# A change to a kernel

A Trainium2 kernel in raw Bass. Each change is traced through the code before it is run; then its result is given, and at the end why.

## The inputs

From the reference program:

~~~python
D_MODEL = 2048
BATCH = 1
SEQ = 256
DEPTH = 1
N_MIXERS = 2
N_META = 16
CONV_WIDTH = 31
HEAD_DIM = 64
N_HEADS = D_MODEL // HEAD_DIM
N_KV_HEADS = N_HEADS // 8
GROUP = N_HEADS // N_KV_HEADS
WINDOW = 128
BLOCK = 128
N_BUCKETS = 32
MAX_DISTANCE = 128
D_FF = ((8 * D_MODEL + 3 * 256 - 1) // (3 * 256)) * 256
QKV_WIDTH = (N_HEADS + 2 * N_KV_HEADS) * HEAD_DIM
RMS_EPS = 1e-6
LN_EPS = 1e-5
NEG_INF = -1e30
CHUNK = 64
FOX_HEADS = 8
FOX_HEAD_DIM = 128
FOX_WIDTH = FOX_HEADS * FOX_HEAD_DIM
Q_BLOCK = 128
FORGET_BIAS_INIT = 3.0
POOL_WINDOWS = (2, 4, 8, 16)
POOL_GROUPS = len(POOL_WINDOWS)
POOL_WIDTH = 1024
POOL_GROUP_DIM = POOL_WIDTH // POOL_GROUPS
N_BRANCHES = 2
IN_SPLITS = (
    FOX_WIDTH,
    2 * FOX_WIDTH,
    3 * FOX_WIDTH,
    3 * FOX_WIDTH + FOX_HEADS,
    3 * FOX_WIDTH + FOX_HEADS + POOL_WIDTH,
)
IN_COLS = 3 * FOX_WIDTH + FOX_HEADS + POOL_WIDTH + N_BRANCHES * D_MODEL
PEER_HEADS = 8
PEER_KEYS = 128
PEER_EXPERTS = PEER_KEYS * PEER_KEYS
def setup_inputs(seed=0):
    out = dict(first_inputs(seed))
    for name, value in second_inputs(seed + 1).items():
        if name != "x":
            out[name + "_2"] = value
    return out
def setup_inputs(seed=0):
    import zlib
    import numpy as np
    out = dict(_drawn_inputs(seed))
    spreads = {}
    factors = {'norm_ffn_post': 3.568,
     'norm1_g_2': 5.072,
     'q_norm_g_2': 8.0,
     'k_norm_g_2': 22.011,
     'pool_scale_2': 17.574,
     'norm2_g_2': 30.344}
    for name, (base, spread) in spreads.items():
        noise = np.random.default_rng([zlib.crc32(name.encode()), seed]).standard_normal(out[name].shape)
        drawn = base * np.exp(spread * noise) if base else spread * noise
        out[name] = jnp.asarray(drawn.astype(out[name].dtype))
    for name, factor in factors.items():
        out[name] = (out[name] * factor).astype(out[name].dtype)
    return out
~~~

## The kernel

This version passes the check below. Parts that the changes do not touch are left out, as marked.

~~~python
from contextlib import ExitStack, contextmanager
import numpy as np
import concourse.bass as bass
from concourse import mybir
D = 2048
T, META = 256, 16
TT = T // 128
KT = D // 128
L = META + T
FF = 5632
TAPS = 31
HEADS, HD = 8, 128
# ... lines 13 to 15 left out
PH, TOPK, NKEYS = 8, 16, 128
SLOTS = PH * TOPK
DENSE = 40
# ... lines 19 to 31 left out
COLUMNS = [("g_mix", KT), ("b_a", KT), ("b_g", KT), ("w_dw", KT * TAPS), ("b_dw", KT), ("ln_g", KT),
           ("ln_b", KT), ("g_q", 1), ("g_k", 1), ("pool_scale", 8)]
COL = {}
for _name, _n in COLUMNS:
# ... lines 36 to 43 stand in the diff
    out.update({f"full{b}": k for b, k in full.items()})
    out.update({f"empty{b}": k for b, k in empty.items()})
    if "used" in out:
        out["split"] = out["hi"] = out["used"]
        out["quad"] = out["used"] // 4
    return out
# ... lines 50 to 57 stand in the diff
    "ln": per_round(root=1, ln=7, silu=7, silu_hi=4, act=4, full=each((0, 1)), empty=each((0, 1))),
    "w_out": per_round(used=4, full={0: 1}, empty=each((0, 1))),
    "post": per_round(ssq=2, ms=2, root=2, rstd=1, xn=8, res=8, evac=8, full=each(BANKS8), empty=each(BANKS8)),
    "ffn": per_round(used=12, gate=4, hf=4, hhi=4, hlo=4, full={**each((0, 2, 4, 6), 2), **each((1, 3, 5))}, empty=each(BANKS8, 2)),
    "qk": per_round(used=4, full=each((0, 1, 2)), empty=each(range(4))),
    "forget": per_round(z_step=2, z_ln=1, logf=1, full=each((6, 7)), empty=each((6, 7))),
    "head_sums": per_round(qsq=4, root=1, rs=1, full={5: 1}, empty={5: 1}),
    "head_scales": per_round(full=each((6, 7), 4), empty=each((6, 7), 4)),
    "v": per_round(used=4, full={4: 1}, empty=each((4, 5))),
    "cum": per_round(lfb=1, full={6: 1}, empty={6: 1}),
# ... lines 68 to 84 left out
SHRINK = 2.0 ** -16
# ... lines 86 to 130 left out
    def after(self, key, k):
        base = self.base.get(key, 0)
        assert isinstance(base, int) or self.low.get(key, 0) + k > 0, (key, k)
        return base + k
# ... lines 135 to 154 left out
def two_layers(nc, stream, dense_u, taps, columns, x, meta, b_out, g_mix_post, g_ffn, g_ffn_post, g_norm1, g_norm2, w_forget,
# ... lines 156 to 158 left out
    K, Q = 1024, 32
    at = (nc.sbuf_base + 63) // 64 * 64
    names = set()
    def place(name, shape, offset, dt=f32):
        assert name not in names
        names.add(name)
        return nc.alloc_sbuf_tensor_at(name, shape, dt, offset=offset)
# ... lines 166 to 171 left out
    cols = keep("s_cols", [128, NCOLS])
    before_ident = at
    ident = keep("s_ident", [128, 128])
    before_ones = at
    ones = keep("s_ones", [128, 128])
# ... lines 177 to 182 left out
    stat = keep("s_stat", [128, 16])
# ... lines 184 to 191 left out
    xres = keep("s_xres", [128, TT, D])
    ring0 = at
    raw = [keep(f"s_raw{i}", [128, 2048]) for i in range(4)]
    w_hi = [keep(f"s_w_hi{i}", [128, 2048], f32r) for i in range(2)]
    w_lo = [keep(f"s_w_lo{i}", [128, 2048], f32r) for i in range(2)]
    a_both = keep("s_a", [128, 2, KT, L], f32r)
    a_hi, a_lo = a_both[:, 0], a_both[:, 1]
# ... lines 199 to 205 stand in the diff
    cvg = place("s_cvg", [128, 4, CVG], S + 0)
    cacc = place("s_cacc", [128, 2, T], S + 4864)
    sig = place("s_sig", [128, 4, L], S + 6912)
    tap_blocks = [place(f"s_tap_blocks{i}", [128, 4, STEPS, Q], S + at_k * K) for i, at_k in enumerate((11, 75))]
    turned = [place(f"s_turned{i}", [128, 4, SPAN], S + 66 * K + i * 4544) for i in range(2)]
    shift = place("s_shift", [128, T], S + 15 * K)
    cvo = place("s_cvo", [128, KT, T], S + 16 * K)
    sq = place("s_sq", [128, KT, T], S + 32 * K)
    mean = place("s_mean", [128, T], S + 48 * K)
    rstd = place("s_rstd", [128, T], S + 49 * K)
# ... lines 216 to 258 left out
    NE = len(panel_early)
    score = place("s_score", [128, TT * PH, 2 * NKEYS], S + 16 * K)
    NU, NV, NW, NH, BATCH, LAG = 5, 7, 4, 4, 4, 4
# ... lines 262 to 317 left out
    put_by = nc.dram_tensor("put_by", (2, 128, D), f32, kind="Internal").ap()
    with ExitStack() as ctx:
        bank = [ctx.enter_context(nc.psum_tensor(f"bank{b}", [128, 512], f32)) for b in range(8)]
        def sem(name):
            return ctx.enter_context(nc.semaphore(name))
# ... lines 323 to 329 stand in the diff
        dve_passed = sem("dve_passed")
# ... lines 331 to 337 stand in the diff
        const_ready, stat_clear = sem("const_ready"), sem("stat_clear")
        evac_hi = sem("evac_hi")
        ssq_ready = sem("ssq_ready")
# ... lines 341 to 348 stand in the diff
        taps_loaded = [sem(f"taps_loaded{i}") for i in range(2)]
        taps_used, tile_turned = sem("taps_used"), sem("tile_turned")
        sample_full, shift_ready, square_ready = sem("sample_full"), sem("shift_ready"), sem("square_ready")
# ... lines 352 to 384 left out
        def four_tiles(b):
            return bank[b][:, :].rearrange("p (a t) -> p a t", a=4)
        block = ctx.enter_context(nc.Block())
# ... lines 388 to 396 stand in the diff
            with sp.Fori(1, NPANELS // 4) as q:
                for s in range(4):
                    sp.wait_ge(panel_used, q * 4 + (s - 4 + 1 + 1))
                    sp.dma_start(raw[s][:, :], panels[bass.ds(q, 1), s].rearrange("a p n -> (a p) n"))\
                        .then_inc(raw_loaded[s], 16)
            for d in range(NE, 2 * DENSE):
                if d == DENSE:
                    sp.wait_ge(panel_used, NPANELS + 1 + DENSE)
                    sp.wait_ge(one_key_used, 4)
                    sp.dma_start(xn_late[:, :], put_by[0]).then_inc(xn_back, 16)
                    sp.wait_ge(one_key_used, 8)
                    sp.dma_start(xres_late[:, :], put_by[1]).then_inc(xres_back, 16)
                if DENSE <= d < DENSE + 2:
                    sp.wait_ge(one_key_used, 12 + 4 * (d - DENSE))
                if d < NE + 2:
                    sp.wait_ge(split_ready, NSPLITS - 3 + d - NE)
                else:
                    sp.wait_ge(panel_used, NPANELS + 1 + d + 1 - 2)
                src = dense_u[d] if d < DENSE else expert_v[(SPARSE + d - DENSE) * NKEYS:(SPARSE + d - DENSE + 1) * NKEYS, :]
                r = (d - NE) % 2
                sp.dma_start(raw[r][:, :], src).then_inc(raw_loaded[r], 16)
            for t in range(TT):
                for q in range(4):
                    sp.wait_ge(out_ready, 4 * t + q + 1)
# ... lines 421 to 423 left out
            sp.wait_ge(stored, 16 * 16 * TT)
        @block.gpsimd
        def _(pool):
            n = Counts()
            pool.memset(ident[:, :], 0.0).then_inc(pool_step, 1)
            pool.memset(ones[:, :], 1.0).then_inc(pool_step, 1)
# ... lines 430 to 440 left out
            for t in range(TT):
                pool.wait_ge(x_loaded[t], 16)
# ... lines 443 to 447 left out
                ins.then_inc(pool_step, 1)
                n.base["pool_step"] += 1
            def link(ins):
# ... lines 451 to 456 stand in the diff
                pool.dma_start(tap_blocks[k % 2][:, :, :, :].rearrange("p g m c -> p (g m c)"), taps[k]).then_inc(taps_loaded[k % 2], 16)
            pool.wait_ge(panel_used, 1 + 32 + 6)
            pool.dma_start(gffn_row[:, :], g_ffn_post.partition_broadcast(128)).then_inc(rows_loaded, 16)
# ... lines 460 to 462 left out
            for stage, times in (("norm0", 1), ("presplit", 1), ("w_in", 1), ("unsplit", 1), ("ln", 1), ("w_out", 4), ("post", 2), ("ffn", FF // 512)):
# ... lines 464 to 477 left out
            for g, w in enumerate(POOL_WINDOWS):
                src, s = pin[:, 2 * g:2 * g + 2, :], 1
                own = src
                for k in range(g + 1):
                    dst = (win_a, win_b)[k % 2][:, :, :]
# ... lines 483 to 491 left out
                pool.tensor_tensor(some, some, own[:, :, PADP:], ALU.subtract).then_inc(mixed_ready, 1)
# ... lines 493 to 501 left out
            pool.dma_start(put_by[1], xres[:, 1, :]).then_inc(late_stored, 16)
# ... lines 503 to 551 left out
        def _(act):
            n = Counts()
            def col(name, k):
                return cols[:, COL[name] + k:COL[name] + k + 1]
            def split_hi(c):
                s = (c + 1) % 4
                act.wait_ge(raw_loaded[s], n.after("quad", (c + 1) // 4 + 1) * 16)
                act.wait_ge(panel_used, n.after("used", c))
                act.activation(w_hi[s % 2][:, :], raw[s][:, :], ACT.Copy).then_inc(hi_ready, 1)
            def chunk_squared(src, junk, t, c, first):
                part = slice(c * 512, (c + 1) * 512)
# ... lines 563 to 568 left out
            def root(k, width=TT):
                act.wait_ge(ms_ready, n.after("ms", k))
                act.activation(stat[:, 4:4 + width], stat[:, 4:4 + width], ACT.Sqrt).then_inc(root_ready, 1)
            def mean_root(k):
                act.wait_ge(ms_ready, n.after("ms", k))
                act.activation(stat[:, 4:4 + TT], stat[:, 0:TT], ACT.Sqrt, scale=1.0 / D, bias=stat[:, 8:9]).then_inc(root_ready, 1)
            def early_root():
                act.activation(stat[:, 10:11], stat[:, 10:11], ACT.Sqrt)
            def transposed_hi():
                for b in range(4):
                    for t in range(TT):
                        act.wait_ge(bank_full[4 * t + b], n.after(f"full{4 * t + b}", 1))
                        where = slice(t * 128, (t + 1) * 128)
                        act.activation(a_hi[:, 4 * b:4 * b + 4, where], four_tiles(4 * t + b), ACT.Copy).then_inc(evac_hi, 1)
            with n.rounds(act, "norm0"):
                act.wait_ge(stat_clear, 1)
                act.activation(stat[:, 7:8], stat[:, 7:8], ACT.Sqrt)
                def own_root(k, rows, c):
                    act.wait_ge(ssq_ready, n.after("ssq", k))
                    act.activation(stat[rows, 4 + c:5 + c], stat[rows, c:c + 1], ACT.Sqrt, scale=1.0 / D, bias=stat[rows, 8:9])\
                        .then_inc(root_ready, 1)
                act.wait_ge(meta_loaded, 16)
                act.activation(meta_junk[:, :], meta_sb[:, :], ACT.Square,
                               accum_out=stat[0:META, 2:3]).then_inc(ssq_ready, 1)
# ... lines 593 to 613 stand in the diff
                if k >= 2:
                    act.wait_ge(taps_used, k - 1)
                for x in range(8 * part, 8 * part + 8):
                    g, s = x // SHIFTS, x % SHIFTS
                    ins = act.activation(turned[k % 2][s * Q:(s + 1) * Q, g, :], cvg[g * Q:(g + 1) * Q, j, META + s:META + s + SPAN], ACT.Copy)
                if part or k == NTURNED - 1:
                    ins.then_inc(tile_turned, 1)
            def conv_squared(first, last):
                act.wait_ge(conv_ready, last)
                act.activation(sq[:, first:last, :], cvo[:, first:last, :], ACT.Square).then_inc(square_ready, 1)
            def first_split(c):
                s = (c + 1) % 4
                act.wait_ge(raw_loaded[s], 16)
                act.activation(w_hi[s % 2][:, :], raw[s][:, :], ACT.Copy).then_inc(hi_ready, 1)
# ... lines 628 to 639 stand in the diff
                first_split(2)
                for i in range(4):
                    for p in range(8):
                        if p % 2 == 0 and i + p:
                            gate_sigmoid(*divmod(4 * i + p // 2 - 1, 4))
                        if (i, p) == (1, 0):
                            act.wait_ge(sample_full, 1)
                            act.activation(shift[:, :], bank[2][:, 0:T], ACT.Copy, scale=1.0 / 256).then_inc(shift_ready, 1)
# ... lines 648 to 659 left out
                act.activation(cacc[:, 1, :], bank[5][:, 0:T], ACT.Copy, scale=1.0 / Q).then_inc(bank_empty[5], 1)
            def late_split(s):
                act.wait_ge(raw_loaded[s], n.after("quad", 1) * 16)
                act.activation(w_hi[s % 2][:, :], raw[s][:, :], ACT.Copy).then_inc(hi_ready, 1)
# ... lines 664 to 668 left out
            with n.rounds(act, "ln"):
                act.wait_ge(bank_empty[1], n.after("empty1", 1))
                act.activation(rstd[:, :], rstd[:, :], ACT.Sqrt, bias=stat[:, 9:10]).then_inc(root_ready, 1)
                for m in range(7):
# ... lines 673 to 677 left out
                    if m > 4:
                        act.wait_ge(silu_ready, n.after("silu", m + 1))
                        act.activation(a_hi[:, some, 0:T], sq[:, some, :], ACT.Copy).then_inc(silu_hi, 1)
                for g in range(2):
                    some = slice(4 * g, 4 * g + 4)
                    act.activation(a_hi[:, some, 0:T], sq[:, some, :], ACT.Copy).then_inc(silu_hi, 1)
# ... lines 684 to 696 left out
            rows_squared(3).then_inc(ssq_ready, 1)
            def post(base):
# ... lines 699 to 704 left out
                ins.then_inc(ssq_ready, 1)
# ... lines 706 to 709 left out
            def hidden_hi(blk):
                for f in range(2 * blk, 2 * blk + 2):
                    act.wait_ge(hf_ready, n.after("hf", f + 1))
                    act.activation(h_hi[:, f, :], hf[:, f, :], ACT.Copy).then_inc(hhi_ready, 1)
# ... lines 714 to 734 left out
            with n.rounds(act, "ffn"):
# ... lines 736 to 740 left out
                ins.then_inc(ssq_ready, 1)
            with n.rounds(act, "post"):
                post(12)
            def copies_out(i, dst, offset):
                for j in range(4):
                    if j < 3:
                        act.wait_ge(bank_full[j], n.after(f"full{j}", 1))
                    else:
                        act.wait_ge(panel_used, n.after("used", 4))
                    act.activation(dst[:, bass.ds(i * 4 + j, 1), offset:offset + T].rearrange("p a t -> p (a t)"),
                                   bank[j][:, 0:T], ACT.Copy).then_inc(bank_empty[j], 1)
            def heads_squared(i):
                act.wait_ge(bank_empty[3], n.after("empty3", 0))
                act.activation(qsq[:, 4 * i:4 * i + 4, :], qk[:, 4 * i:4 * i + 4, :], ACT.Square).then_inc(qsq_ready, 1)
# ... lines 755 to 763 left out
            def log_sigmoid():
                with n.rounds(act, "forget"):
                    act.wait_ge(bank_full[6], n.after("full6", 1))
                    act.activation(four_z[:, :], bank[6][:, 0:T], ACT.Copy).then_inc(bank_empty[6], 1)
                    split_hi(0)
                    split_hi(1)
                    act.wait_ge(bank_empty[7], n.after("empty7", 1))
                    act.activation(fg[:, 1, :], fg[:, 0, :], ACT.Abs).then_inc(z_step, 1)
                    act.wait_ge(z_step, n.after("z_step", 1))
                    act.activation(fg[:, 1, :], fg[:, 1, :], ACT.Exp, scale=-1.0).then_inc(z_step, 1)
                    act.wait_ge(z_step, n.after("z_step", 2))
                    act.activation(fg[:, 2, :], fg[:, 1, :], ACT.Ln, bias=1.0).then_inc(z_ln, 1)
# ... lines 776 to 790 left out
            for r in range(2):
                with n.rounds(act, "v"):
                    for c in range(4):
                        split_hi(c)
                    for t in range(TT):
                        if t == 0:
                            act.wait_ge(bank_full[4], n.after("full4", 1))
                        else:
                            act.wait_ge(panel_used, n.after("used", 4))
                        act.activation(vrow[:, t, r * 512:(r + 1) * 512], bank[4 + t][:, :], ACT.Copy).then_inc(bank_empty[4 + t], 1)
            n.past("cum")
            n.past("score", HEADS // 2)
            def exponentials():
                with n.rounds(act, "softmax"):
                    act.wait_ge(negmax_ready, n.after("negmax", 1))
                    for h in range(HEADS):
                        act.activation(lg0[:, h, :], lg0[:, h, :], ACT.Exp, bias=negmax[:, h:h + 1],
                                       accum_out=den[:, h:h + 1])
                        ins = act.activation(lg1[:, h, :], lg1[:, h, :], ACT.Exp, bias=negmax[:, HEADS + h:HEADS + h + 1],
                                             accum_out=den[:, HEADS + h:HEADS + h + 1])
# ... lines 811 to 901 left out
            def score_banks(two):
                with n.rounds(act, "keys_6" if two % 2 else "keys_4"):
                    for t in range(TT):
                        b = 4 + (2 * two + t) % 4
                        act.wait_ge(bank_full[b], n.after(f"full{b}", 1))
                        rows = score_row(t * PH + 2 * two)
# ... lines 908 to 942 left out
            def one_spread(g, q, s):
                own = slice(q * Q, (q + 1) * Q)
                return act.activation(spread[g % NW][s * Q:(s + 1) * Q, q, :], shifted[own, :], ACT.Copy,
                                      scale=hid[g % NH][own, s:s + 1])
# ... lines 947 to 955 left out
            def gelu_of(g, some):
                act.activation(gelu[g % NH][:, some], adot[g % NH][:, some], ACT.Gelu_apprx_tanh, scale=1.0 / SHRINK).then_inc(gelu_ready, 1)
# ... lines 958 to 974 left out
            def slots_transposed(t):
                act.wait_ge(bank_full[6 + t], slots_full[t])
                act.activation(slots_t[t][:, :], bank[6 + t][:, 0:3 * SLOTS], ACT.Copy).then_inc(bank_empty[6 + t], 1)
# ... lines 978 to 988 left out
            def one_keys(f):
# ... lines 990 to 993 left out
                four = key_four(f)
                for e in range(4):
                    token = (4 * f + e) % 128
                    ins = act.activation(four[:, e * NKEYS:(e + 1) * NKEYS], iota_f[:, :], ACT.Abs, scale=-1.0,
                                         bias=slots_t[t][:, SLOTS + token:SLOTS + token + 1])
                ins.then_inc(distance_ready, 1)
                act.wait_ge(distance_ready, f + 1)
                act.activation(four, four, ACT.Relu, scale=-1.0, bias=1.0).then_inc(one_key_ready, 1)
# ... lines 1002 to 1037 left out
        def _(dve):
            n = Counts()
            def col(name, k):
                return cols[:, COL[name] + k:COL[name] + k + 1]
# ... lines 1042 to 1046 left out
            def link(ins):
                step(ins)
                settled()
# ... lines 1050 to 1054 left out
            def mean_square(k, width=TT):
                dve.wait_ge(ssq_ready, n.after("ssq", k))
                dve.tensor_scalar(stat[:, 4:4 + width], stat[:, 0:width], 1.0 / D, RMS_EPS, ALU.mult, ALU.add)\
                    .then_inc(ms_ready, 1)
            def inverse(k, width=TT):
                dve.wait_ge(root_ready, n.after("root", k))
                dve.reciprocal(stat[:, 4:4 + width], stat[:, 4:4 + width]).then_inc(rstd_ready, 1)
            def mean_sum(k, first):
                dve.wait_ge(ssq_ready, n.after("ssq", k))
                dve.tensor_reduce(stat[:, 0:TT], parts[:, first:first + 8].rearrange("p (t c) -> p t c", t=TT), AX.X, ALU.add)\
                    .then_inc(ms_ready, 1)
            def transposed_lo(b):
                for t in range(TT):
                    dve.wait_ge(evac_hi, n.after("evac", 2 * b + t + 1))
                    where = slice(t * 128, (t + 1) * 128)
                    four = slice(4 * b, 4 * b + 4), where
                    dve.tensor_tensor(a_lo[:, *four], four_tiles(4 * t + b), a_hi[:, *four].bitcast(f32), ALU.subtract)\
                        .then_inc(bank_empty[4 * t + b], 1)
            dve.memset(stat[:, 8:9], RMS_EPS)
            dve.memset(stat[:, 9:10], LN_EPS)
            dve.memset(stat[:, 10:11], 1.0)
            dve.memset(stat[:, 0:8], 1.0).then_inc(stat_clear, 1)
            dve.wait_ge(const_ready, 3)
            link(dve.tensor_copy(inv_count[:, :], inv_count_i[:, :]))
            dve.reciprocal(inv_count[:, :], inv_count[:, :]).then_inc(counts_ready, 1)
            with n.rounds(dve, "norm0"):
                def own_inverse(k, rows, c):
# ... lines 1082 to 1117 stand in the diff
                    dve.wait_ge(bank_empty[2 * j], n.after(f"empty{2 * j}", i + 1))
                for tap in range(first, end):
                    w = feature("w_dw", i, j, TAPS, tap)
                    u = cvg[:, j, META + tap:META + tap + T]
                    acc = cacc[:, tap % 2, :]
                    if tap == 0:
                        step(dve.tensor_scalar(acc, u, w, feature("b_dw", i, j), ALU.mult, ALU.add))
                        continue
                    if tap == 1:
                        step(dve.scalar_tensor_tensor(acc, u, w, shift[:, :], ALU.mult, ALU.subtract) if i else
# ... lines 1128 to 1135 left out
            def turned_out(k):
                i, j = TURNED_TILES[k]
                dve.wait_ge(taps_used, k + 1)
                if k:
                    dve.scalar_tensor_tensor(cvo[:, 4 * i + j, :], bank[2 * j][:, 0:T], feature("b_dw", i, j), shift[:, :],
                                             ALU.add, ALU.subtract).then_inc(conv_ready, 1)
                else:
                    dve.tensor_scalar(cvo[:, 4 * i + j, :], bank[2 * j][:, 0:T], feature("b_dw", i, j), None, ALU.add).then_inc(conv_ready, 1)
# ... lines 1144 to 1190 left out
            def silu_lo(m):
                some = slice(4 * ((m + 2) % 4), 4 * ((m + 2) % 4) + 4)
                dve.wait_ge(silu_hi, n.after("silu_hi", m + 1))
                dve.tensor_tensor(a_lo[:, some, 0:T], sq[:, some, :], a_hi[:, some, 0:T].bitcast(f32), ALU.subtract).then_inc(act_ready, 1)
            with n.rounds(dve, "ln"):
                dve.wait_ge(bank_full[0], n.after("full0", 1))
                dve.tensor_scalar(mean[:, :], bank[0][:, 0:T], 1.0 / D, None, ALU.mult).then_inc(bank_empty[0], 1)
                dve.wait_ge(bank_empty[0], n.after("empty0", 1))
# ... lines 1199 to 1203 left out
                dve.wait_ge(root_ready, n.after("root", 1))
# ... lines 1205 to 1220 left out
            for i in range(4):
                with n.rounds(dve, "w_out"):
# ... lines 1223 to 1225 left out
                    for t in range(TT):
                        if t == 0:
                            dve.wait_ge(bank_full[0], n.after("full0", 1))
                        else:
                            dve.wait_ge(panel_used, n.after("used", 4))
                        part = slice(i * 512, (i + 1) * 512)
                        dve.tensor_tensor(yrow[:, t, part], bank[t][:, :], bout_row[:, part], ALU.add).then_inc(bank_empty[t], 1)
# ... lines 1233 to 1235 left out
            def normed_chunk(dst, row, c):
                part = slice(c * 512, (c + 1) * 512)
# ... lines 1238 to 1240 left out
            def post(row, pre_row):
                def gains(t, c):
                    part = slice(c * 512, (c + 1) * 512)
# ... lines 1244 to 1248 left out
                dve.wait_ge(root_ready, n.after("root", 1))
# ... lines 1250 to 1254 left out
                for c in range(4):
                    part = slice(c * 512, (c + 1) * 512)
# ... lines 1257 to 1263 left out
                dve.wait_ge(rstd_ready, n.after("rstd", 1))
# ... lines 1265 to 1273 left out
            def ffn(first, last=False):
                def halves_added(dst, b, used, k):
                    if b % 2:
                        dve.wait_ge(panel_used, n.after("used", used))
                    else:
                        dve.wait_ge(bank_full[b], n.after(f"full{b}", k))
                    dve.tensor_reduce(dst, bank[b][:, :].rearrange("p (h t) -> p t h", h=2), AX.X, ALU.add).then_inc(bank_empty[b], 1)
                def hidden_parts(blk):
# ... lines 1282 to 1286 left out
                    for f in range(2 * blk, 2 * blk + 2):
                        dve.wait_ge(hhi_ready, n.after("hhi", f + 1))
                        dve.tensor_tensor(h_lo[:, f, :], hf[:, f, :], h_hi[:, f, :].bitcast(f32), ALU.subtract).then_inc(hlo_ready, 1)
# ... lines 1290 to 1306 left out
                for b in range(8):
# ... lines 1308 to 1312 left out
                    dst = yrow[:, t, c * 512:(c + 1) * 512]
# ... lines 1314 to 1506 left out
            for i in range(4):
                with n.rounds(dve, "w_out_2"):
# ... lines 1509 to 1511 left out
                    for t in range(TT):
# ... lines 1513 to 1516 left out
                        dst = xres[:, t, i * 512:(i + 1) * 512]
# ... lines 1518 to 1542 left out
            def best_keys(th, half):
                keys_of = slice(half * NKEYS, (half + 1) * NKEYS)
                part = slice(half * TOPK, (half + 1) * TOPK)
# ... lines 1546 to 1581 left out
            def dot(k):
# ... lines 1583 to 1588 left out
                for h in range(2):
                    half = slice(h * D // 2, (h + 1) * D // 2)
                    ins = dve.tensor_tensor_reduce(out=u_slot[r][:, half], in0=u_slot[r][:, half],
                                                   in1=xn_late[:, half] if t else xn[:, 0, half],
                                                   scale=SHRINK, scalar=0.0, op0=ALU.mult, op1=ALU.add,
                                                   accum_out=halfdot[g % NH][:, h * BATCH + s:h * BATCH + s + 1])
# ... lines 1595 to 1602 left out
            def one_keys_2(m):
# ... lines 1604 to 1608 left out
                columns = [slots_t[m // 16][:, kind * SLOTS + first:kind * SLOTS + first + 8].unsqueeze(2).to_broadcast([128, 8, DENSE])
# ... lines 1610 to 1612 left out
                dve.tensor_tensor(eight, eight, columns[1], ALU.mult).then_inc(one_key_2_ready, 1)
# ... lines 1614 to 1701 left out
        def _(pe):
            n = Counts()
            def into(b, k):
                wait(pe, bank_empty[b], n.after(f"empty{b}", k))
# ... lines 1706 to 1725 left out
            def feature_major(banks, tokens, c0, panels, kper, k, only=None, ready=None, between=None, double=False):
                width = len(banks) * 128
                for c in only or range(panels):
                    s = panel(c0 + c)
                    for j, b in enumerate(banks):
                        for kk in range(kper):
# ... lines 1732 to 1736 left out
                            if ready and j == 0 and kt % 4 == 0:
                                pe.wait_ge(bank_empty[4 + kt // 4], ready[kt // 4])
# ... lines 1739 to 1746 left out
            def token_major(banks, only=range(4), ready=None):
                for c in only:
                    s = panel(c)
                    for t, b in enumerate(banks):
                        for kk in range(4):
# ... lines 1752 to 1757 left out
                            ins = product(bank[b][:, :], (a_hi[:, kt, tile], a_lo[:, kt, tile]),
                                          (w_hi[s][:, where], w_lo[s][:, where]), kt == 0, kt == KT - 1)
# ... lines 1760 to 1762 left out
                            ins.then_inc(bank_full[b], 1)
            def tokens(k):
                return a_hi[:, k, 0:T], a_lo[:, k, 0:T]
            def both_tokens(k):
# ... lines 1767 to 1785 stand in the diff
                i, j = TURNED_TILES[k]
                pe.wait_ge(bank_empty[2 * j], n.after(f"empty{2 * j}", i + 1))
                pe.wait_ge(taps_loaded[k % 2], 16 * (k // 2 + 1))
                pe.wait_ge(tile_turned, k + 1 + (k == NTURNED - 1))
                for m in range(STEPS):
                    for g in range(4):
# ... lines 1792 to 1794 left out
            def group_sum(b, src, k, g, start, stop):
                return pe.matmul(bank[b][g * Q:(g + 1) * Q, 0:T], ones[:, 0:Q], src[:, k, :], start=start, stop=stop)
            n.past("presplit")
            with n.rounds(pe, "w_in"):
                for i in range(4):
                    for p in range(8):
# ... lines 1801 to 1805 left out
                        into(p, i)
                        if c < 2:
                            pe.wait_ge(raw_loaded[c], 16)
                        else:
                            s = panel(c)
# ... lines 1811 to 1816 stand in the diff
                            else:
                                ins = product(bank[p][:, 0:L], (w_hi[s][:, where], w_lo[s][:, where]), (a_hi[:, k, :], a_lo[:, k, :]),
                                              start, stop)
# ... lines 1820 to 1845 left out
            with n.rounds(pe, "ln"):
# ... lines 1847 to 1852 left out
                pe.wait_ge(conv_ready, KT - 1)
# ... lines 1854 to 1856 left out
                pe.wait_ge(conv_ready, KT)
                pe.matmul(bank[0][:, 0:T], ones[:, :], cvo[:, KT - 1, :], start=False, stop=True).then_inc(bank_full[0], 1)
                pe.wait_ge(square_ready, 7)
                pe.matmul(bank[1][:, 0:T], ones[:, :], sq[:, KT - 1, :], start=False, stop=True).then_inc(bank_full[1], 1)
# ... lines 1861 to 1873 left out
            with n.rounds(pe, "w_out"):
                plain_panels()
                token_major((0, 1), only=(2, 3), ready=lambda c, kk: kk or pe.wait_ge(act_ready, c - 1))
            with n.rounds(pe, "w_out", 3):
                token_major((0, 1), ready=lambda c, kk: kk or c > 1 or pe.wait_ge(act_ready, c + 3))
# ... lines 1879 to 1904 left out
            ready = [n.after(f"empty{b}", 0) for b in range(4, 8)]
# ... lines 1906 to 1911 left out
            ready = [n.after(f"empty{b}", 0) for b in range(4, 8)]
# ... lines 1913 to 2059 left out
            ready = [n.after(f"empty{b}", 0) for b in range(4, 8)]
# ... lines 2061 to 2080 left out
            def residual(t):
                for q in range(4):
                    for c in range(4):
                        part = slice(c * 512, (c + 1) * 512)
# ... lines 2085 to 2087 left out
            def dense_u_panel(d):
# ... lines 2089 to 2096 left out
                source = panel_early[d] if d < NE else raw[(d - NE) % 2]
# ... lines 2098 to 2117 left out
            def token_four(f):
# ... lines 2119 to 2123 left out
                four = key_four(f)
# ... lines 2125 to 2243 left out
~~~

## The check

Each version is built for the chip and then run in the instruction-level simulator with its race detector on. The run must end, and the outputs must be finite and agree with the reference within bounds. A version can fail by a data race, a semaphore race, a deadlock, NaN or inf, wrong values, a read of memory that it has not written, or a refusal by the build. The simulator fills memory that was never written with NaN and refuses most reads of bytes that still belong to an earlier tile.

## Change 1, to the kernel above

~~~diff
--- before.py
+++ after.py
@@ -36,8 +36,6 @@
     COL[_name] = sum(n for _, n in COLUMNS[:len(COL)])
 NCOLS = sum(n for _, n in COLUMNS)
 BANKS8 = range(8)
-ACT_BANKS = ((0, 0), (0, 2), (1, 1))
-DVE_BANKS = ((0, 1), (0, 3), (1, 0), (1, 2), (1, 3))
 def per_round(**signals):
     full, empty = signals.pop("full", {}), signals.pop("empty", {})
     out = dict(signals)
@@ -50,8 +48,7 @@
 def each(banks, k=1):
     return {b: k for b in banks}
 PER_ROUND = {
-    "norm0": dict(per_round(ssq=3, root=3, rstd=3, xs=4, xs_late=4, full=each(BANKS8),
-                            empty={**each(BANKS8), 7: 2}), used=1),
+    "norm0": dict(per_round(ssq=3, root=3, rstd=3, full=each(BANKS8), empty={**each(BANKS8), 3: 2, 7: 2}), used=1),
     "presplit": per_round(split=-1, hi=-1),
     "w_in": per_round(used=32, conv=16, full=each((3, 5)), empty={**each(BANKS8, 4), 3: 5, 5: 5}),
     "unsplit": per_round(split=-2, hi=-2),
@@ -199,7 +196,11 @@
     S = at
     a_f = place("s_a_f", [128, KT, L], S + 32 * K)
     xs = place("s_xs", [128, TT, D], S + 16 * K)
-    xs0 = place("s_xs0", [128, TT, D], S + 0)
+    scaled_f = place("s_scaled_f", [128, KT, L], S + 0)
+    factors = place("s_factors", [128, L], S + 17 * K)
+    x_junk = place("s_x_junk", [128, D], S + 24 * K)
+    rows_of = place("s_rows_of", [128, TT, 128], S + 75 * K)
+    meta_rows_of = place("s_meta_rows_of", [META, META], S + 76 * K)
     meta_sb = place("s_meta", [META, D], S + 16 * K)
     meta_junk = place("s_meta_junk", [META, D], S + 66 * K)
     CVG = TAPS - 1 + L + 2
@@ -323,7 +324,6 @@
         raw_loaded = [sem(f"raw_loaded{i}") for i in range(4)]
         hi_ready = sem("hi_ready")
         split_ready = sem("split_ready")
-        xs_late_ready = sem("xs_late_ready")
         panel_used = sem("panel_used")
         bank_full = [sem(f"bank_full{b}") for b in range(8)]
         bank_empty = [sem(f"bank_empty{b}") for b in range(8)]
@@ -331,7 +331,9 @@
         dve_step = sem("dve_step")
         pool_step = sem("pool_step")
         x_loaded = [sem(f"x_loaded{t}") for t in range(TT)]
-        meta_loaded, cols_loaded = sem("meta_loaded"), sem("cols_loaded")
+        meta_loaded, cols_loaded, gain_loaded = sem("meta_loaded"), sem("cols_loaded"), sem("gain_loaded")
+        rows_of_ready, factors_full = sem("rows_of_ready"), sem("factors_full")
+        scaled_ready, gate_scaled = sem("scaled_ready"), sem("gate_scaled")
         rows_loaded, small_loaded, late_loaded = sem("rows_loaded"), sem("small_loaded"), sem("late_loaded")
         gpre_loaded, gnorm1_loaded = sem("gpre_loaded"), sem("gnorm1_loaded")
         row_squared = sem("row_squared")
@@ -341,8 +343,6 @@
         ms_ready = sem("ms_ready")
         root_ready = sem("root_ready")
         rstd_ready = sem("rstd_ready")
-        xs_ready = sem("xs_ready")
-        meta_scaled = sem("meta_scaled")
         res_ready = sem("res_ready")
         conv_ready = sem("conv_ready")
         a_hi_ready, a_lo_ready = sem("a_hi_ready"), sem("a_lo_ready")
@@ -388,9 +388,10 @@
         @block.sync
         def _(sp):
             sp.dma_start(meta_sb[:, :], meta).then_inc(meta_loaded, 16)
-            for t in range(TT):
-                sp.dma_start(xres[:, t, :], x[t * 128:(t + 1) * 128, :]).then_inc(x_loaded[t], 16)
-            sp.dma_start(cols[:, :], columns).then_inc(cols_loaded, 16)
+            sp.dma_start(xres[:, 0, :], x[0:128, :]).then_inc(x_loaded[0], 16)
+            sp.dma_start(cols[:, 0:KT], columns[:, 0:KT]).then_inc(gain_loaded, 16)
+            sp.dma_start(xres[:, 1, :], x[128:256, :]).then_inc(x_loaded[1], 16)
+            sp.dma_start(cols[:, KT:], columns[:, KT:]).then_inc(cols_loaded, 16)
             for s in range(4):
                 sp.dma_start(raw[s][:, :], stream[s]).then_inc(raw_loaded[s], 16)
             panels = stream.rearrange("(q s) p n -> q s p n", s=4)
@@ -451,6 +452,7 @@
                 step(ins)
                 pool.wait_ge(pool_step, n.base["pool_step"])
             pool.wait_ge(panel_used, 1 + 2)
+            pool.wait_ge(a_lo_ready, 4)
             for k in range(NTURNED):
                 if k >= 2:
                     pool.wait_ge(taps_used, k - 1)
@@ -593,21 +595,21 @@
                 own_root(1, slice(0, META), 2)
                 for t in range(TT):
                     act.wait_ge(x_loaded[t], 16)
-                    act.activation(xs0[:, t, :], xres[:, t, :], ACT.Square, accum_out=stat[:, t:t + 1]).then_inc(ssq_ready, 1)
+                    act.activation(x_junk[:, :], xres[:, t, :], ACT.Square, accum_out=stat[:, t:t + 1]).then_inc(ssq_ready, 1)
                     own_root(2 + t, slice(0, 128), t)
+                act.wait_ge(factors_full, 1)
+                act.activation(factors[:, :], bank[3][:, 0:L], ACT.Copy).then_inc(bank_empty[3], 1)
                 act.wait_ge(cols_loaded, 16)
-                for t, b in ACT_BANKS:
-                    act.wait_ge(bank_full[4 * t + b], n.after(f"full{4 * t + b}", 1))
-                    for q in range(4):
-                        k = 4 * b + q
-                        ins = act.activation(a_f[:, k, META + t * 128:META + (t + 1) * 128],
-                                             bank[4 * t + b][:, q * 128:(q + 1) * 128], ACT.Copy, scale=col("g_mix", k))
-                    ins.then_inc(bank_empty[4 * t + b], 1)
             def gate_sigmoid(i, j):
                 act.wait_ge(panel_used, n.after("used", 8 * i + 2 * j + 2))
                 if i:
                     act.wait_ge(bank_empty[2 * j], n.after(f"empty{2 * j}", i))
-                act.activation(sig[:, j, :], bank[2 * j + 1][:, 0:L], ACT.Sigmoid, bias=col("b_g", 4 * i + j)).then_inc(bank_empty[2 * j + 1], 1)
+                if (i, j) == (0, 1):
+                    act.wait_ge(bank_empty[0], n.after("empty0", 1))
+                if i + j == 0:
+                    act.wait_ge(gate_scaled, 1)
+                source = bank[2 * j + 1][:, 0:L] if i + j else sig[:, 0, :]
+                act.activation(sig[:, j, :], source, ACT.Sigmoid, bias=col("b_g", 4 * i + j)).then_inc(bank_empty[2 * j + 1], 1)
             def tile_shifts(k, part):
                 i, j = TURNED_TILES[k]
                 act.wait_ge(bank_empty[2 * j], n.after(f"empty{2 * j}", i + 1))
@@ -628,12 +630,9 @@
             shifts_in = {(i, p): (2 * i + (0 if p > 1 else -1), p % 2) for i in range(4) for p in (0, 1, 4, 5) if i or p > 1}
             shifts_in.update({(3, 6): (7, 0), (3, 7): (7, 1)})
             for g in range(4):
-                for b in (g, 4 + g):
-                    act.wait_ge(bank_empty[b], n.after(f"empty{b}", 0))
-                if g == 0:
-                    act.wait_ge(bank_empty[7], n.after("empty7", -1))
+                act.wait_ge(scaled_ready, g + 1)
                 four = slice(4 * g, 4 * g + 4)
-                act.activation(a_hi[:, four, :], a_f[:, four, :], ACT.Copy).then_inc(a_hi_ready, 1)
+                act.activation(a_hi[:, four, :], scaled_f[:, four, :], ACT.Copy).then_inc(a_hi_ready, 1)
             n.past("presplit")
             with n.rounds(act, "w_in"):
                 first_split(1)
@@ -1082,36 +1081,50 @@
                     dve.wait_ge(root_ready, n.after("root", k))
                     dve.reciprocal(stat[rows, 4 + c:5 + c], stat[rows, 4 + c:5 + c]).then_inc(rstd_ready, 1)
                     dve.wait_ge(rstd_ready, n.after("rstd", k))
-                own_inverse(1, slice(0, META), 2)
-                dve.tensor_scalar(meta_sb[:, :], meta_sb[:, :], stat[0:META, 6:7], None, ALU.mult).then_inc(meta_scaled, 1)
-                for t, ready in ((0, xs_ready), (1, xs_late_ready)):
-                    own_inverse(2 + t, slice(0, 128), t)
-                    for c in range(4):
-                        part = slice(c * 512, (c + 1) * 512)
-                        dve.tensor_scalar(xs0[:, t, part], xres[:, t, part], stat[:, 4 + t:5 + t], None, ALU.mult).then_inc(ready, 1)
-                dve.wait_ge(cols_loaded, 16)
+                def rows_spread(dst, rows, c):
+                    dve.tensor_scalar(dst, ident[rows, rows], stat[rows, 4 + c:5 + c], None, ALU.mult).then_inc(rows_of_ready, 1)
+                def with_gain(t, b):
+                    dve.wait_ge(bank_full[4 * t + b], n.after(f"full{4 * t + b}", 1))
+                    gains = cols[:, COL["g_mix"] + 4 * b:COL["g_mix"] + 4 * b + 4].unsqueeze(2).to_broadcast([128, 4, 128])
+                    dve.tensor_tensor(a_f[:, 4 * b:4 * b + 4, META + t * 128:META + (t + 1) * 128], four_tiles(4 * t + b), gains,
+                                      ALU.mult).then_inc(bank_empty[4 * t + b], 1)
+                dve.wait_ge(gain_loaded, 16)
                 dve.wait_ge(panel_used, n.after("used", 1))
                 gains = cols[:, COL["g_mix"]:COL["g_mix"] + KT].unsqueeze(2).to_broadcast([128, KT, META])
                 dve.tensor_tensor(a_f[:, :, 0:META], bank[7][:, 0:KT * META].rearrange("p (k m) -> p k m", k=KT), gains,
                                   ALU.mult).then_inc(bank_empty[7], 1)
-                for t, b in DVE_BANKS:
-                    dve.wait_ge(bank_full[4 * t + b], n.after(f"full{4 * t + b}", 1))
-                    gains = cols[:, COL["g_mix"] + 4 * b:COL["g_mix"] + 4 * b + 4].unsqueeze(2).to_broadcast([128, 4, 128])
-                    dve.tensor_tensor(a_f[:, 4 * b:4 * b + 4, META + t * 128:META + (t + 1) * 128], four_tiles(4 * t + b), gains,
-                                      ALU.mult).then_inc(bank_empty[4 * t + b], 1)
-                dve.memset(cvg[:, :, TAPS - 1 + L:], 0.0)
-                link(dve.memset(cvg[:, :, 0:TAPS - 1], 0.0))
+                own_inverse(1, slice(0, META), 2)
+                rows_spread(meta_rows_of[:, :], slice(0, META), 2)
+                for t in range(TT):
+                    for b in range(3):
+                        with_gain(t, b)
+                    own_inverse(2 + t, slice(0, 128), t)
+                    rows_spread(rows_of[:, t, :], slice(0, 128), t)
+                    with_gain(t, 3)
+                for b in range(8):
+                    dve.wait_ge(bank_empty[b], n.after(f"empty{b}", 2 if b in (3, 7) else 1))
+                for g in range(4):
+                    four = slice(4 * g, 4 * g + 4)
+                    dve.tensor_tensor(scaled_f[:, four, :], a_f[:, four, :], factors[:, :].unsqueeze(1).to_broadcast([128, 4, L]),
+                                      ALU.mult).then_inc(scaled_ready, 1)
                 for g in range(4):
                     four = slice(4 * g, 4 * g + 4)
                     dve.wait_ge(a_hi_ready, g + 1)
-                    dve.tensor_tensor(a_lo[:, four, :], a_f[:, four, :], a_hi[:, four, :].bitcast(f32), ALU.subtract).then_inc(a_lo_ready, 1)
+                    dve.tensor_tensor(a_lo[:, four, :], scaled_f[:, four, :], a_hi[:, four, :].bitcast(f32), ALU.subtract).then_inc(a_lo_ready, 1)
+                dve.wait_ge(a_lo_ready, 4)
+                dve.wait_ge(cols_loaded, 16)
+                dve.memset(cvg[:, :, TAPS - 1 + L:], 0.0)
+                link(dve.memset(cvg[:, :, 0:TAPS - 1], 0.0))
             def feature(name, i, j, per=1, k=0):
                 first = COL[name] + (4 * i + j) * per + k
                 return cols[:, first:first + 1]
             def glu(i, j):
                 dve.wait_ge(panel_used, n.after("used", 8 * i + 2 * j + 2))
+                if i + j == 0:
+                    dve.tensor_tensor(sig[:, 0, :], bank[1][:, 0:L], factors[:, :], ALU.mult).then_inc(gate_scaled, 1)
+                    link(dve.tensor_tensor(sig[:, 1, :], bank[0][:, 0:L], factors[:, :], ALU.mult))
                 dve.wait_ge(bank_empty[2 * j + 1], n.after(f"empty{2 * j + 1}", i + 1))
-                dve.scalar_tensor_tensor(cvg[:, j, TAPS - 1:TAPS - 1 + L], bank[2 * j][:, 0:L], feature("b_a", i, j), sig[:, j, :],
+                dve.scalar_tensor_tensor(cvg[:, j, TAPS - 1:TAPS - 1 + L], bank[2 * j][:, 0:L] if i + j else sig[:, 1, :], feature("b_a", i, j), sig[:, j, :],
                                          ALU.add, ALU.mult).then_inc(bank_empty[2 * j], 1)
             def conv(i, j, first, end):
                 if first == 0:
@@ -1767,19 +1780,29 @@
                 return a_both[:, :, k, 0:T]
             pe.wait_ge(const_ready, 3)
             with n.rounds(pe, "norm0"):
-                pe.wait_ge(meta_scaled, 1)
+                pe.wait_ge(meta_loaded, 16)
                 for k in range(KT):
                     ins = pe.transpose(bank[7][:, k * META:(k + 1) * META], meta_sb[:, k * 128:(k + 1) * 128], ident[0:META, 0:META])
                 ins.then_inc(panel_used, 1)
-                for t, ready in ((0, xs_ready), (1, xs_late_ready)):
+                for t in range(TT):
+                    pe.wait_ge(x_loaded[t], 16)
                     for b in range(4):
-                        pe.wait_ge(ready, b + 1)
                         if 4 * t + b == 7:
                             into(7, 1)
                         for q in range(4):
                             k = 4 * b + q
-                            ins = pe.transpose(bank[4 * t + b][:, q * 128:(q + 1) * 128], xs0[:, t, k * 128:(k + 1) * 128], ident[:, :])
+                            ins = pe.transpose(bank[4 * t + b][:, q * 128:(q + 1) * 128], xres[:, t, k * 128:(k + 1) * 128], ident[:, :])
                         ins.then_inc(bank_full[4 * t + b], 1)
+                for b in (0, 1, 2, 4, 5, 6):
+                    into(b, 1)
+                into(3, 1)
+                into(7, 2)
+            def factors_spread():
+                pe.wait_ge(rows_of_ready, 3)
+                pe.matmul(bank[3][:, 0:META], ones[0:META, :], meta_rows_of[:, :], start=True, stop=True)
+                for t in range(TT):
+                    ins = pe.matmul(bank[3][:, META + t * 128:META + (t + 1) * 128], ones[:, :], rows_of[:, t, :], start=True, stop=True)
+                ins.then_inc(factors_full, 1)
             for b in range(8):
                 into(b, 0)
             def conv_tile(k):
@@ -1811,6 +1834,8 @@
                             if c == 2:
                                 pe.wait_ge(a_lo_ready, 4)
                         for k in range(KT):
+                            if (c, k) == (0, 3):
+                                factors_spread()
                             where, start, stop = slice(k * 128, (k + 1) * 128), k == 0, k == KT - 1
                             if c < 2:
                                 ins = pe.matmul(bank[p][:, 0:L], raw[c][:, where], a_f[:, k, :], start=start, stop=stop)
~~~

### Trace

Step 1. The hunks, in order.
- `ACT_BANKS` and `DVE_BANKS` are dropped.
- `norm0` loses its xs counts, and `empty` becomes 2 for banks 3 and 7, 1 elsewhere.
- Buffers: `xs0` goes; `scaled_f`, `factors`, `x_junk`, `rows_of` and `meta_rows_of` come.
- Semaphores: `xs_ready`, `xs_late_ready` and `meta_scaled` go; `gain_loaded`, `rows_of_ready`, `factors_full`, `scaled_ready` and `gate_scaled` come.
- sp splits the `cols` load in two.
- pool adds a wait on `a_lo_ready` 4 before the taps loads.
- ACT squares into `x_junk`, copies bank 3 to `factors`, and drops its gain evacuations; `gate_sigmoid` takes tile 0 from `sig`; `a_hi` comes from `scaled_f`.
- DVE makes the diagonal rows, all gain evacuations and `scaled_f`; `glu` scales tile 0 afterwards.
- PE transposes unscaled `meta_sb` and `xres`, gains `into` waits, defines `factors_spread`, and calls it in `w_in` at `(c, k) == (0, 3)`.

Step 2. Buffer places, in bytes from S. `scaled_f` is 16*272*4 = 17408, so 0 to 17K. `factors` is 1088 bytes from 17K. `meta_sb` is 16K to 24K, `x_junk` 24K to 32K, `a_f` 32K to 49K. `meta_junk` is 66K to 74K. `rows_of` is 75K to 76K, and `meta_rows_of` is 64 bytes at 76K. Is the overlap of `factors` and the end of `scaled_f` with `meta_sb` ordered? ACT's own Square of `meta_sb` is followed by `own_root`, which waits `ssq_ready`. PE's transposes of it end in `panel_used`, on which DVE waits. Both precede any write that depends on `factors_full`. The second tap block, at 75K, lies over `rows_of`, and its DMA waits `a_lo_ready` 4, which comes after `factors_full`. These places are ordered.

Step 3. Loads. DVE reads `g_mix`, columns 0 to 15, after `gain_loaded` 16. The remaining columns have `cols_loaded`, waited on by both DVE and ACT before their bias reads. PE waits `meta_loaded` 16 and `x_loaded[t]` 16 before its transposes. Each new semaphore has its own DMA, so no count is shared. This closes.

Step 4. DVE in `norm0`. First the meta gains from bank 7 after `panel_used` 1: `bank_empty[7]` = 1. Then `own_inverse(1, ...)`, whose last line waits `rstd_ready`, then `rows_spread` of meta: `rows_of_ready` = 1. For t = 0: banks 0, 1, 2, then inverse and `rows_spread` (2), then bank 3: `bank_empty[3]` = 1. For t = 1: banks 4, 5, 6, `rows_spread` (3), bank 7 (second): `bank_empty[7]` = 2. PE supplies all of these: bank 7 is rewritten only after `into(7, 1)`. ACT's `x_junk` squares are kept apart by `own_root`'s wait on `ssq_ready`. Operands are legal: one PSUM input per VectorE instruction, and fp32 ones.

Step 5. DVE then runs `dve.wait_ge(bank_empty[b], n.after(f"empty{b}", 2 if b in (3, 7) else 1))`. For b = 3 it needs 2. The second increment is ACT's `act.activation(factors[:, :], bank[3][:, 0:L], ACT.Copy).then_inc(bank_empty[3], 1)`, behind `act.wait_ge(factors_full, 1)`. The only printed increment of `factors_full` is the last matmul of `factors_spread`, so the whole chain needs PE to reach that call.

Step 6. Does PE reach it? In `norm0` PE ends with `into(b, 1)` for 0, 1, 2, 4, 5, 6, then `into(3, 1)`, then `into(7, 2)`. By step 4 the values are 1, 1 and 2, so all pass. Here bank 3 is deliberately asked for only 1, the DVE evacuation.

The `with n.rounds(pe, "norm0")` block then closes, and `factors_spread` is only defined. Next come the unchanged lines, at the indentation of the `with`:
`for b in range(8):` / `into(b, 0)`.
`into` is `wait(pe, bank_empty[b], n.after(f"empty{b}", k))`, and `after` returns `base + k`. What is the base of `empty3` at that point? `norm0` now carries `empty={**each(BANKS8), 3: 2, 7: 2}`, so one finished round moves it to 2. The body of `rounds` is left out, but later code needs exactly this move: `into(p, i)` in `w_in` with i = 0 and p = 3 must stand for both `norm0` evacuations.

So for b = 0, 1, 2 the waits are for 1 and pass. For b = 3 PE waits for `bank_empty[3]` >= 2.

Step 7. Can anything else supply that second increment? Printed writers of `bank_empty[3]` up to here are `with_gain(0, 3)` (one) and the ACT copy of `factors` (one). Later ones, `gate_sigmoid(0, 1)` onwards, lie behind PE's `w_in` products and behind ACT's own wait on `factors_full` in program order. The call to `factors_spread` lies inside `for k in range(KT)` of `w_in`, after this loop in PE's stream. PE therefore waits on ACT's copy, ACT waits on `factors_full`, and `factors_full` waits on PE. DVE stops at its b = 3 wait, and pool at `panel_used` 3. The helper `wait` is left out; a form that elided an already satisfied wait would not elide 2 here, since only 1 had been waited for.

Step 8. Could the old arrangement have hidden this? Before the change `empty3` was 1 per `norm0`, all from evacuations that needed nothing later from PE, so the loop was harmless. The new count of 2 turns the same loop into a demand for work that it precedes.

Step 9. Remaining places, briefly. `factors_spread` inside the bank 0 group writes bank 3 with `start=True`; the clearing of bits is per bank, so bank 0's sum is kept. The three column ranges of bank 3 are each single matmuls, so cleared bits lose nothing. In `gate_sigmoid`, `(0, 1)` waits `bank_empty[0]` before overwriting `sig[:, 1, :]`, which `glu` read. `glu` (0, 0) links its `sig[:, 1, :]` write before reading it. Those places look sound, though none is reached.

Step 10. Weighing. The circular wait at b = 3 rests on no timing: every schedule arrives at it, and no race or bad value was found ahead of it. The remaining doubt is the unseen body of `rounds` and `wait`. The forecast is that the run stops with PE, ACT and DVE waiting on one another at the end of `norm0`.

Verdict before the run: it deadlocks (chance of passing: 4 in 100).

### Result

The version deadlocked.

~~~text
DeadlockException: Deadlock detected!
simulate(): machine quiescent with 6 timeline(s) still parked — deadlock:
  Core 0: ACT waits for PE, PE waits for ACT.
  The program has branches, so an instruction said to be still to come may never run.
  Core 0: ACT is stuck at I-3180 (Activation, kernel.py:601): factors_full (Sem132) is 0 and must be >= 1. PE I-10838 (Matmult, kernel.py:1804) would add 1, but comes 8 instructions after I-10829, where PE is stuck.
  Core 0: PE is stuck at I-10829 (EventSemaphore, just before kernel.py:1841): bank_empty3 (Sem118) is 1 and must be >= 2. ACT I-3180 (Activation, kernel.py:601) would add 1, but ACT is stuck at it; 38 more instructions would add to it.
  Core 0: DVE is stuck at I-6637 (EventSemaphore, just before kernel.py:1108): bank_empty3 (Sem118) is 1 and must be >= 2. ACT I-3180 (Activation, kernel.py:601) would add 1, but ACT is stuck at it; 38 more instructions would add to it.
  Core 0: PL is stuck at I-523 (EventSemaphore, just before kernel.py:459): panel_used (Sem106) is 1 and must be >= 3. PE I-10851 (Matmult, kernel.py:1841) would add 1, but comes 21 instructions after I-10829, where PE is stuck; 219 more instructions would add to it.
  Core 0: SP is stuck at I-21899 (FusedRegOps, just before kernel.py:401): panel_used (Sem106) is 1 and must be >= 2. PE I-10851 (Matmult, kernel.py:1841) would add 1, but comes 21 instructions after I-10829, where PE is stuck; 219 more instructions would add to it.
~~~

## Trying a fix

Steps 6 and 7 found this: PE's stop with bank_empty3 at 1 and 2 required is `into(b, 0)` at b = 3, and factors_full at 0 is ACT's side. The repair can ask for one evacuation there and keep 2 before `w_in` reuses bank 3.

~~~diff
--- before.py
+++ after.py
@@ -1805,5 +1805,5 @@
                 ins.then_inc(factors_full, 1)
             for b in range(8):
-                into(b, 0)
+                into(b, -1 if b == 3 else 0)
             def conv_tile(k):
                 i, j = TURNED_TILES[k]
~~~

With base 2, the loop asks bank 3 for 1, which DVE has supplied, so PE reaches `factors_spread` and ACT supplies the second increment. `into(p, i)` at p = 3 still waits for 2 before overwriting the bank. No semaphore or buffer is added. The risk is a second fault in the newly reached part: the reused places of `scaled_f` and `factors`, the changed `glu`, or left-out users of `cols`; the printed orders look closed. Chance of passing: 80 in 100.

The patched version passed the check.

The run confirms that asking bank 3 for 1 in the loop breaks the circle, and that nothing behind the stop fails the check; the patched version was not run on a chip. It cures the fault and gives up no overlap or part of the change. The loop's eight waits now ask only for values that `norm0` already waited for, so they add no order. The waits after the loop needed no mending.

## Why change 1 failed

The rule, an engine stops at a wait that cannot be satisfied until its own later instruction has run, comes from the code and the message. In the passing kernel `norm0` counted one increment for bank 3, from a DVE evacuation that needed nothing later from PE.

A chip would hang as well: the Trainium skill's page "Debugging Trainium Hangs" lists unsatisfiable semaphore waits as a cause. Not run on one.

The trace in hindsight. Step 6 decided it, with step 7 closing the circle.

Step 3, "Each new semaphore has its own DMA": of the five new ones only `gain_loaded` is raised by a DMA. Step 10, "PE, ACT and DVE waiting on one another": the message's cycle is ACT and PE; DVE only waits, and nothing printed in the cycle waits for it.

Step 6 rested on the left-out body of `rounds`, and step 7 on the left-out `wait`; the result settles both, since PE did stop for 2. Step 9's places lie past the stop in the failing run, and the patched version, which keeps them, ran clean.

To carry over. When a change raises a semaphore's count per round and the extra increment depends on work that an engine issues later, recheck every unchanged wait on that semaphore with the new base, above all those ahead of that work on the same engine.
